# A change to a kernel

A Trainium2 kernel in raw Bass. Each change is traced through the code before it is run; then its result is given, and at the end why.

## The inputs

From the reference program:

~~~python
D_MODEL = 1024
BATCH = 1
SEQ = 512
DEPTH = 1
CHUNK = 64
N_MEM = 256
RWKV_WIDTH = D_MODEL // 2
RWKV_HEAD = 64
RWKV_HEADS = RWKV_WIDTH // RWKV_HEAD
LORA_W = 32
LORA_A = 32
LORA_G = 96
LNX_EPS = 64e-5
SWA_WIDTH = D_MODEL - RWKV_WIDTH
SWA_HEAD = 64
SWA_Q_HEADS = SWA_WIDTH // SWA_HEAD
SWA_KV_HEADS = 2
SWA_REP = SWA_Q_HEADS // SWA_KV_HEADS
WINDOW = 128
WIN_CHUNKS = WINDOW // CHUNK
WIN = WIN_CHUNKS * CHUNK
N_BUCKETS = 32
MAX_DISTANCE = 128
MEM_HEADS = 4
MEM_HEAD = D_MODEL // MEM_HEADS
N_KEYS = 128
N_EXPERTS = N_KEYS * N_KEYS
PEER_HEADS = 8
PEER_TOPK = 16
PEER_DKEY = 256
PEER_HALF = PEER_DKEY // 2
PEER_BLOCK = 128
RMS_EPS = 1e-6
NEG_INF = -1e30
RWKV_SPLITS = (RWKV_WIDTH, RWKV_WIDTH, RWKV_WIDTH, LORA_W, LORA_A, LORA_G)
RWKV_COLS = sum(RWKV_SPLITS)
SWA_Q_COLS = SWA_Q_HEADS * SWA_HEAD
SWA_KV_COLS = SWA_KV_HEADS * SWA_HEAD
SWA_COLS = SWA_Q_COLS + 2 * SWA_KV_COLS
IN_COLS = RWKV_COLS + SWA_COLS
~~~

The reference program's inputs, by name, type and shape:

~~~text
x: float32 [1, 512, 1024]
mem: float32 [1, 256, 1024]
g_mix: float32 [1, 1024]
w_in: float32 [1, 1024, 2464]
mu_shift: float32 [1, 1696]
w0: float32 [1, 512]
w_up: float32 [1, 32, 512]
a0: float32 [1, 512]
a_up: float32 [1, 32, 512]
g_up: float32 [1, 96, 512]
k_k: float32 [1, 512]
k_a: float32 [1, 512]
r_k: float32 [1, 8, 64]
lnx_w: float32 [1, 512]
lnx_b: float32 [1, 512]
sinks: float32 [1, 8]
rel_bias: float32 [32, 8]
w_out: float32 [1, 1024, 1024]
g_mem: float32 [1, 1024]
g_memkv: float32 [1, 1024]
w_mq: float32 [1, 1024, 1024]
w_mkv: float32 [1, 1024, 2048]
w_mo: float32 [1, 1024, 1024]
g_ffn: float32 [1, 1024]
w_pq: float32 [1, 1024, 2048]
sub_keys: float32 [1, 8, 2, 128, 128]
expert_u: float32 [1, 16384, 1024]
expert_v: float32 [1, 16384, 1024]
g_final: float32 [1024]
~~~

## The kernel

This version passes the check below. Parts that the changes do not touch are left out, as marked.

~~~python
from contextlib import ExitStack, contextmanager
import concourse.bass as bass
import numpy as np
from concourse import mybir
F32 = mybir.dt.float32
F32R = mybir.dt.float32r
U32 = mybir.dt.uint32
ALU = mybir.AluOpType
ACT = mybir.ActivationFunctionType
AX = mybir.AxisListType.X
P = 128
D = 1024
KD = D // P
T = 512
NT = T // P
# ... lines 16 to 19 left out
HD = 64
CH = 64
# ... lines 22 to 26 left out
BUCKETS = 32
MH, MHD = 4, 256
TOPK = 16
NKEYS = 128
PH = 8
RMS_EPS = 1e-6
# ... lines 33 to 41 left out
C_GMIX, C_GMEM, C_GKV = 42, 50, 58
N_PAR = 66
C_OMU, C_OKA = 66, 80
# ... lines 45 to 53 left out
N_MK, N_MV, N_WO, N_MQ, N_MO = 4, 4, 4, 4, 4
S_MK = N_IN
S_MV = S_MK + N_MK
S_WO = S_MV + N_MV
S_MQ = S_WO + N_WO
S_MO = S_MQ + N_MQ
N_SLABS = S_MO + N_MO
# ... lines 61 to 63 left out
    def at(self, col, *dims):
        n = int(np.prod(dims))
        v = self.t[:, col:col + n]
        if len(dims) == 2:
            v = v.rearrange("p (a b) -> p a b", b=dims[1])
        if len(dims) == 3:
            v = v.rearrange("p (a b c) -> p a b c", b=dims[1], c=dims[2])
        return v
class Memory:
    def __init__(self, nc, arena, start):
        at = Arena(arena).at
        def rounded(name, col, *dims):
            return nc.alloc_sbuf_tensor_at(name, [P, *dims], F32R, offset=start + 4 * col)[...]
        def parts(name, hi, lo):
            return tuple([rounded(f"{name}_{part}{k}", c + T * k, T) for k in range(KD)]
                         for part, c in (("hi", hi), ("lo", lo)))
        self.con = at(0, N_CON)
        self.par = at(N_CON, N_PARX)
# ... lines 82 to 88 left out
        self.w_lo = [rounded(f"w_lo{i}", col + KD * T + i * SLAB, SLAB) for i in range(NSLAB)]
        base = col + KD * T + NSLAB * SLAB
        big = NF * T
        self.ident = self.con[:, K_ID:K_ID + P]
# ... lines 93 to 125 left out
        self.w_hi_mix = [rounded("w_hi_mix0", b[16] + KD * T, SLAB), rounded("w_hi_mix1", b[9], SLAB)]
        self.xin = at(b[6], NT, D)
        self.xsq = at(b[8], D)
        self.hid0 = at(b[14], D)
        self.qT = at(b[8], NF, T)
        self.kpad = at(b[15], 2, 2, T)
        self.vs = at(b[16] + KD * T + SLAB, NT, P)
        self.vT = at(b[16] + KD * T + SLAB + T, T)
        self.bias = at(b[10] + SLAB - big, HEADS, KEYS)
        self.pb = at(b[11], HEADS, 256)
        self.pt = at(b[12], 4, 4, P)
        self.kmT = at(b[0], KD, NMEM)
        self.vm = at(b[1], 2, D)
        self.memx = at(b[13], 2, D)
        self.memT = at(b[12], KD, NMEM)
# ... lines 141 to 147 stand in the diff
        self.qmT = at(b[10], KD, T)
        self.pm = [at(b[8] + 1024 * i, NT, NMEM) for i in range(2)]
        self.pmT = [at(b[13], 2, T), at(b[9], 2, T)]
        self.square = at(b[12], D)
        self.oT = parts("oT", 1792, b[14])
        w = base - NSLAB * SLAB
        assert w == 1792 + KD * T
        self.htok = at(1792, NT, D)
        self.tT = at(w, KD, T)
        self.pslab = [at(b[12 + i] + 1024, KD, P) for i in range(2)]
        self.skT = at(b[6], 2 * PH, NKEYS)
        self.gf = at(b[7], D)
        self.gff = at(b[7] + D, D)
        self.x2 = self.x1
        self.ring = [at(b[i], 2 * D) for i in (0, 1, 4, 5, 8, 9, 10, 11)]
# ... lines 163 to 191 left out
def chain(eng, sem):
    n = [0]
    def link(ins):
        n[0] += 1
        ins.then_inc(sem, 1)
        eng.wait_ge(sem, n[0])
# ... lines 198 to 225 left out
def high_part(act, S, slabs, w_hi, n, base):
# ... lines 227 to 230 left out
    act.activation(w_hi[n % 2][:, 0:whole.shape[1]], whole, ACT.Copy).then_inc(S["w_hi"], 1)
def low_parts(pool, S, slabs, w_hi, w_lo, first, last, base):
    for n in range(first, last):
        whole = slabs[n][0]
        pool.wait_ge(S["w_hi"], n - base + 1)
        width = whole.shape[1]
        pool.tensor_tensor(w_lo[n % NSLAB][:, 0:width], whole, w_hi[n % 2][:, 0:width].bitcast(F32),
                           ALU.subtract).then_inc(S["w_lo"], 1)
# ... lines 239 to 244 left out
def block_mix(nc, m, ps, S, dram, slabs):
    proj_act = 7
    with nc.Block() as block:
        @block.sync
        def _(sp):
            for t in range(NT):
                sp.dma_start(m.xin[:, t, :], dram["x"][t * P:(t + 1) * P, :]).then_inc(S[f"x_in{t}"], 16)
            sp.dma_start(m.con, dram["con"]).then_inc(S["con"], 16)
            sp.dma_start(m.par[:, 0:N_PAR], dram["par"]).then_inc(S["par"], 16)
            load_slabs(sp, S, slabs, 0, NSLAB)
            sp.dma_start(m.bias, dram["bias"]).then_inc(S["bias"], 16)
            sp.dma_start(m.sinks, dram["sinks"].to_broadcast([P, HEADS])).then_inc(S["bias"], 16)
            sp.wait_ge(S["zeros"], 1)
            sp.dma_start(m.lora_w[0:LW, :], dram["lora"][0:LW, :]).then_inc(S["lora"], 16)
            sp.dma_start(m.lora_a[LW:LW + LA, :], dram["lora"][LW:LW + LA, :]).then_inc(S["lora"], 16)
            sp.dma_start(m.gup[0:LG, :], dram["g_up"]).then_inc(S["lora"], 16)
            sp.dma_start(m.memx, dram["mem"].rearrange("(t p) d -> p t d", p=P)).then_inc(S["mem_in"], 16)
            load_slabs(sp, S, slabs, NSLAB, N_IN + NSLAB)
        @block.gpsimd
        def _(pool):
            low_parts(pool, S, slabs, m.w_hi_mix, m.w_lo, 0, 1, 0)
            pool.wait_ge(S["w_lo"], 1)
# ... lines 267 to 284 left out
        def _(pe):
            pe.wait_ge(S["con"], 16)
            pe.wait_ge(S["xn"], NT)
# ... lines 288 to 298 left out
            def project(n, slab, w, lo):
                hi = m.w_hi_mix[slab % 2][:, 0:KD * w].rearrange("p (k c) -> p k c", k=KD)
                low = m.w_lo[slab % NSLAB][:, 0:KD * w].rearrange("p (k c) -> p k c", k=KD)
                pe.wait_ge(S["w_lo"], slab + 1)
# ... lines 303 to 359 left out
        def _(act):
            for t in range(NT):
                act.wait_ge(S[f"x_in{t}"], 16)
                act.activation(m.xsq, m.xin[:, t, :], ACT.Square, accum_out=m.stat[:, t:t + 1]).then_inc(S["ss"], 1)
                act.wait_ge(S["ss"], t + 1)
            high = lambda n: high_part(act, S, slabs, m.w_hi_mix, n, 0)
            act.wait_ge(S["var"], 1)
            act.activation(m.stat[:, 4:8], m.stat[:, 4:8], ACT.Sqrt).then_inc(S["rstd"], 1)
            high(0)
            act.wait_ge(S["par"], 16)
            for k in range(KD):
# ... lines 371 to 373 left out
                act.activation(m.hT[0][k], ps[:, k, :], ACT.Copy,
                               scale=m.par[:, C_GMIX + k:C_GMIX + k + 1]).then_inc(S["hT_a"], 1)
            act.wait_ge(S["mem_in"], 16)
            for t in range(2):
                act.wait_ge(S["ss"], NT + t)
                act.activation(m.hid0, m.memx[:, t, :], ACT.Square, accum_out=m.stat[:, 56 + t:57 + t]).then_inc(S["ss"], 1)
            act.wait_ge(S["var"], 2)
            act.activation(m.stat[:, 58:60], m.stat[:, 58:60], ACT.Sqrt).then_inc(S["rstd"], 1)
            for n in range(proj_act):
# ... lines 383 to 385 left out
                elif n < 6:
                    for e in range(2):
                        half = slice(HD * e, HD * (e + 1))
# ... lines 389 to 395 left out
            def unshifted(n, dst, rows, c):
                act.wait_ge(S["proj_ps"], n + 1)
                act.activation(dst, ps[0:rows, n % 2, :], ACT.Copy,
                               scale=m.par[0:rows, C_OMU + c:C_OMU + c + 1]).then_inc(S["part"], 1)
# ... lines 400 to 403 left out
            act.activation(m.vs, ps[:, 4, :].rearrange("p (t v) -> p t v", t=NT), ACT.Copy).then_inc(S["vs"], 1)
            for t in range(NT):
                lo = P if t == 0 else CH
                act.wait_ge(S["negm"], t + 1)
                for h in range(HEADS):
                    act.activation(m.pb[:, h, lo:256], m.pb[:, h, lo:256], ACT.Exp, bias=m.stat[:, 16 + h:17 + h],
                                   accum_out=m.stat[:, 24 + h:25 + h])
# ... lines 411 to 416 left out
                for j in range(4):
# ... lines 418 to 422 left out
                    act.activation(w[:, :, c:2, :], v[:, :, c:2, :], ACT.Copy).then_inc(S["pt"], 1)
        @block.vector
        def _(dve):
            link = chain(dve, S["dve_mix"])
            dve.wait_ge(S["ss"], NT)
            link(dve.tensor_scalar(m.stat[:, 8:12], m.stat[:, 0:4], 1.0 / D, RMS_EPS, ALU.mult, ALU.add))
            dve.reciprocal(m.stat[:, 4:8], m.stat[:, 8:12]).then_inc(S["var"], 1)
# ... lines 430 to 447 left out
            parts = [0]
# ... lines 449 to 484 left out
def block_rwkv(nc, m, ps, S, dram, slabs):
# ... lines 486 to 510 left out
    with nc.Block() as block:
# ... lines 512 to 519 left out
        def _(pe):
# ... lines 521 to 563 left out
            for n in range(N_MV):
                w = weights(S_MV + n, 4)
                half, ks = n // 2, n % 2
# ... lines 567 to 592 left out
            def unit(t, q, step, level):
                g, x, xt, y = m.g[q], m.x[q], m.xt[q], m.y[q]
                if step == "scores":
# ... lines 596 to 598 left out
                    for e in range(2):
                        for k, a in enumerate((m.aa, m.k)):
                            for c, odd in ((0, 0), (1, 1), (1, 0), (0, 1)):
                                h = 4 * q + 2 * e + odd
                                tok = T * (h // 2) + P * t + CH * c
# ... lines 604 to 703 left out
        def _(act):
            act.activation(m.wa[0:LW, :], m.wa[0:LW, :], ACT.Tanh).then_inc(S["lora_in"], 1)
            act.activation(m.gd[0:LG, :], m.gd[0:LG, :], ACT.Sigmoid).then_inc(S["lora_in"], 1)
            for n in range(3 * NF):
                f, kind = n // 3, n % 3
                act.wait_ge(S["lora_ps"], n + 1)
                if kind < 2:
                    c = (C_W0, C_A0)[kind] + f
                    act.activation((m.sg, m.aa)[kind][:, f, :], ps[:, n % 4, :], ACT.Sigmoid,
                                   bias=m.par[:, c:c + 1]).then_inc(S["lora_out"], 1)
                else:
                    act.activation(m.gg[:, f, :], ps[:, n % 4, :], ACT.Copy).then_inc(S["lora_out"], 1)
            for b in range(0, KD // 2, 2):
                act.wait_ge(S["memT_ps"], b + 1)
                for e in range(2):
                    k = 2 * b + e
                    last = act.activation(m.memT[:, k, :], ps[:, 4 + b, 256 * e:256 * (e + 1)], ACT.Copy,
                                          scale=m.par[:, C_GKV + k:C_GKV + k + 1])
                last.then_inc(S["memT_a"], 1)
            for f in range(NF):
                act.wait_ge(S["kk_raw"], f + 1)
                act.activation(m.t1[:, f, :], m.kk[:, f, :], ACT.Square).then_inc(S["kk2"], 1)
            def keys_out(n):
                act.wait_ge(S["km_ps"], n + 1)
                act.activation(m.km0[:, n, :], ps[:, 4 + n % 2, 0:NMEM], ACT.Copy).then_inc(S["km"], 1)
            for f in range(NF):
                act.wait_ge(S["nrm_ps"], f + 1)
                act.activation(m.en[:, f, :], ps[:, 6 + f % 2, :], ACT.Sqrt).then_inc(S["nrm"], 1)
# ... lines 732 to 735 left out
            act.activation(m.sg, m.sg, ACT.Exp, scale=-DECAY).then_inc(S["eprev"], 1)
            act.wait_ge(S["kk_n"], 1)
            act.activation(m.en, m.ll, ACT.Exp, scale=DECAY).then_inc(S["eneg"], 1)
            act.wait_ge(S["eneg"], 1)
            act.activation(m.ll, m.ll, ACT.Exp, scale=-DECAY).then_inc(S["epos"], 1)
            for half in range(2):
                act.wait_ge(S["vm_ps"], 2 * half + 2)
                act.activation(m.vm0[:, :, 512 * half:512 * (half + 1)], ps[:, 2 * half:2 * half + 2, :],
                               ACT.Copy).then_inc(S["vm"], 1)
            for n in range(0, 4 * NT, 2):
                act.wait_ge(S["tok_ps"], n + 1)
                act.activation((m.at_, m.kt, m.vt, m.bt)[n // NT][:, n % NT, :], ps[:, n % 4, :],
                               ACT.Copy).then_inc(S["tok_a"], 1)
            act.wait_ge(S["spill"], 32)
            def unit(t, q, step, level):
                if step == "turn":
                    act.wait_ge(S[f"x_ps{q}"], (LEVELS - 1) * t + 1)
                    act.activation(m.x[q], ps[:, bank(q, 2), :].rearrange("p (a b) -> p a b", a=4),
                                   ACT.Copy).then_inc(S[f"x{q}"], 1)
                elif step == "join":
                    act.wait_ge(S[f"y_ps{q}"], (LEVELS - 1) * t + level)
                    act.activation(m.y[q], ps[:, bank(q, 0), :].rearrange("p (a b) -> p a b", a=4),
                                   ACT.Copy).then_inc(S[f"y{q}"], 1)
                    if level > 1:
                        act.wait_ge(S[f"xt_ps{q}"], (LEVELS - 1) * t + level - 1)
                        act.activation(m.xt[q], ps[:, bank(q, 1), :].rearrange("p (a b) -> p a b", a=4),
                                       ACT.Copy).then_inc(S[f"xt{q}"], 1)
                elif step == "grow" and level == LEVELS - 1:
                    act.wait_ge(S[f"w1_ps{q}"], t + 1)
                    act.activation(m.w1[q], ps[:, bank(q, 2), 0:4 * HD].rearrange("p (a b) -> p a b", a=4),
                                   ACT.Copy).then_inc(S[f"w1{q}"], 1)
                elif step == "solve":
                    act.wait_ge(S[f"gu_ps{q}"], t + 1)
                    act.activation(m.y[q], ps[:, bank(q, 0), :].rearrange("p (a b) -> p a b", a=4),
                                   ACT.Copy).then_inc(S[f"gu{q}"], 1)
                elif step == "apply":
                    for c in range(2):
                        act.wait_ge(S[f"m_ps{q}"], 2 * t + c + 1)
                        act.activation(m.dd[:, 2 * q:2 * q + 2, 2 * t + c, :],
                                       ps[:, bank(q, 1 + c), P:2 * P].rearrange("p (a b) -> p a b", a=2),
                                       ACT.Copy).then_inc(S[f"d_out{q}"], 1)
            def slip(t, i):
                if i == 2:
                    act.wait_ge(S["oc"], t + 1)
                    act.activation(m.sq, m.ob, ACT.Square).then_inc(S["sq"], 1)
                    act.wait_ge(S["lnv"], t + 1)
                    act.activation(m.stat[:, 8:16], m.stat[:, 8:16], ACT.Sqrt).then_inc(S["lnr"], 1)
                elif i == 3:
                    act.wait_ge(S["ln_ps"], t + 1)
                    for f in range(NF):
                        last = act.activation(m.yT[:, f, P * t:P * (t + 1)], ps[:, 7, P * f:P * (f + 1)], ACT.Identity,
                                              scale=m.par[:, C_LW + f:C_LW + f + 1], bias=m.par[:, C_LB + f:C_LB + f + 1])
# ... lines 788 to 802 left out
        def _(dve):
            link = chain(dve, S["dve_rwkv"])
# ... lines 805 to 816 left out
            for f in range(NF):
                dve.wait_ge(S["lora_out"], 3 * f + 1)
                dve.tensor_tensor_scan(m.ll[:, f, :], m.at_[:, 0, :], m.sg[:, f, :], 0.0, ALU.mult,
                                       ALU.add).then_inc(S["scan"], 1)
            dve.wait_ge(S["scan"], NF)
            dve.tensor_tensor(m.sg, m.ll, m.sg, ALU.subtract).then_inc(S["lprev"], 1)
# ... lines 823 to 858 left out
            def unit(t, q, step, level):
                if step == "scores":
# ... lines 861 to 868 left out
                    dve.tensor_tensor(m.xt[q], m.xt[q], spread(m.ident, 1, 4), ALU.add).then_inc(S[f"xt{q}"], 1)
                elif step == "grow":
                    n = (LEVELS - 1) * t + level
                    if level < LEVELS - 1:
                        dve.wait_ge(S[f"x_ps{q}"], n + 1)
                        dve.tensor_tensor(m.x[q], m.x[q], ps[:, bank(q, 2), :].rearrange("p (a b) -> p a b", a=4),
                                          ALU.add).then_inc(S[f"x{q}"], 1)
                    else:
                        dve.wait_ge(S[f"xt_ps{q}"], n)
                        dve.tensor_tensor(m.xt[q], m.xt[q], ps[:, bank(q, 1), :].rearrange("p (a b) -> p a b", a=4),
                                          ALU.add).then_inc(S[f"xt{q}"], 1)
                elif step == "apply":
                    dve.wait_ge(S[f"o_ps{q}"], t + 1)
                    f = slice(2 * q, 2 * q + 2)
                    tok = slice(P * t, P * (t + 1))
# ... lines 884 to 886 left out
                    for c in range(2):
                        dve.wait_ge(S[f"m_ps{q}"], 2 * t + c + 1)
                        dve.wait_ge(S[f"d_out{q}"], 2 * t + c + 1)
                        dve.tensor_tensor(m.mt[:, f, 2 * t + c, :], m.mt[:, f, 2 * t + c, :],
                                          ps[:, bank(q, 1 + c), 0:P].rearrange("p (a b) -> p a b", a=2),
                                          ALU.add).then_inc(S[f"m_out{q}"], 1)
            def slip(t, i):
                mu, var, rs = m.stat[:, 0:8], m.stat[:, 16:24], m.stat[:, 8:16]
                tok = slice(P * t, P * (t + 1))
                if i < 2:
                    c = 2 * t + i
                    dve.wait_ge(S["state_ps"], c + 1)
                    dve.tensor_tensor(m.state[:, c + 1, :, :], ps[:, 6, 0:256].rearrange("p (a b) -> p a b", a=4),
                                      m.dd[:, :, c, :], ALU.add).then_inc(S["state"], 1)
                elif i == 2:
# ... lines 902 to 906 left out
                    link(last)
                    link(dve.tensor_reduce(mu, m.ob, AX, ALU.add))
                    link(dve.tensor_scalar(mu, mu, 1.0 / HD, None, ALU.mult))
                    dve.tensor_tensor(m.ob, m.ob, spread(mu, 2, HD), ALU.subtract).then_inc(S["oc"], 1)
                    dve.wait_ge(S["sq"], t + 1)
                    link(dve.tensor_reduce(var, m.sq, AX, ALU.add))
                    link(dve.tensor_scalar(var, var, 1.0 / HD, LNX_EPS, ALU.mult, ALU.add))
                    dve.reciprocal(rs, var).then_inc(S["lnv"], 1)
                    dve.wait_ge(S["lnr"], t + 1)
                    dve.tensor_tensor(m.ob, m.ob, spread(rs, 2, HD), ALU.mult).then_inc(S["ln"], 1)
                else:
                    dve.wait_ge(S["ya"], t + 1)
                    y = m.yT[:, 0:NF, tok]
                    link(dve.tensor_tensor(y, y, m.bon[:, :, tok], ALU.add))
                    dve.tensor_tensor(y, y, m.gg[:, :, tok], ALU.mult).then_inc(S["ya_out"], 1)
# ... lines 922 to 933 stand in the diff
            sp.dma_start(m.vm.rearrange("p a b -> p (a b)"), dram["vm_spill"]).then_inc(S["km_in"], 16)
            sp.dma_start(m.gff, dram["g_ffn"].to_broadcast([P, D])).then_inc(S["peer_in"], 16)
            sp.dma_start(m.skT, dram["sub_keys"]).then_inc(S["peer_in"], 16)
            sp.dma_start(m.gf, dram["g_final"].to_broadcast([P, D])).then_inc(S["peer_in"], 16)
            load_slabs(sp, S, slabs, S_MQ + NSLAB, N_SLABS)
            for p in range(2):
                sp.dma_start(m.pslab[p], dram["w_pq"][:, 1024 * p:1024 * (p + 1)]).then_inc(S[f"pq_in{p}"], 16)
        @block.tensor
        def _(pe):
            def weights(n, k):
                pe.wait_ge(S["w_lo"], n - S_WO)
                return [v[:, 0:2048].rearrange("p (k c) -> p k c", k=k)
                        for v in (m.w_hi_mem[n % 2], m.w_lo[n % NSLAB])]
            def rows_product(first, count, src, banks, sem):
                for n in range(count):
                    half, ks = n // 2, n % 2
                    whole = first + n == S_WO
                    if whole:
                        slab_landed(pe, S, S_WO)
                        w = m.slab[S_WO % NSLAB][:, 0:2048].rearrange("p (k c) -> p k c", k=4)
                    else:
                        w = weights(first + n, 4)
                        if first + n == S_WO + 1:
                            pe.wait_ge(S["y_lo"], KD)
                    for t in range(NT):
                        for k in range(4):
                            o = ps[:, banks[half] + t, :]
                            start, stop = ks == 0 and k == 0, ks == 1 and k == 3
                            tok = slice(P * t, P * (t + 1))
                            if whole:
                                last = pe.matmul(o, m.yT[:, 4 * ks + k, tok], w[:, k, :], start=start, stop=stop)
# ... lines 965 to 989 stand in the diff
            def scores(h):
                for t in range(NT):
                    if h > 1:
                        pe.wait_ge(S["mexp"], NT * (h - 1))
                    for k in range(2):
                        last = pe.matmul(ps[:, 2 * (h % 2) + t // 2, NMEM * (t % 2):NMEM * (t % 2 + 1)],
                                         m.qmT[:, 2 * h + k, P * t:P * (t + 1)], m.kmT[:, 2 * h + k, :],
                                         start=(k == 0), stop=(k == 1))
                    if t % 2 == 1:
                        last.then_inc(S["ml_ps"], 1)
# ... lines 1000 to 1026 left out
            rows_product(S_MO, N_MO, m.oT, (0, 4), "mo_ps")
            for t in range(NT):
                pe.wait_ge(S["htok"], t + 1)
                for k in range(KD):
                    last = pe.transpose(ps[:, 2 * t + k // 4, P * (k % 4):P * (k % 4 + 1)],
                                        m.htok[:, t, P * k:P * (k + 1)], m.ident)
                last.then_inc(S["tT_ps"], 1)
        @block.gpsimd
        def _(pool):
            low_parts(pool, S, slabs, m.w_hi_mem, m.w_lo, S_WO + 1, N_SLABS, S_WO + 1)
        @block.scalar
        def _(act):
# ... lines 1039 to 1054 stand in the diff
                if n % 2 == 1:
                    high(S_MQ + 2 + n // 2)
            def exps(h):
                if h > 1:
                    act.wait_ge(S["pmT_ps"], h - 1)
                for t in range(NT):
                    n = NT * h + t
                    act.wait_ge(S["mmax"], n // 2 + 1)
                    act.activation(m.pm[h % 2][:, t, :], ps[:, 2 * (h % 2) + t // 2, NMEM * (t % 2):NMEM * (t % 2 + 1)],
                                   ACT.Exp, bias=m.stat[:, 16 + n:17 + n], scale=MEM_SCALE,
                                   accum_out=m.stat[:, 32 + n:33 + n]).then_inc(S["mexp"], 1)
            exps(0)
            exps(1)
            for h in range(MH):
# ... lines 1069 to 1071 left out
                act.activation(m.pmT[h % 2], ps[:, 4:6, :], ACT.Copy).then_inc(S["pmT"], 1)
                if h + 2 < MH:
                    exps(h + 2)
            high(S_MO + 2)
            high(S_MO + 3)
            def turned(t):
                act.wait_ge(S["tT_ps"], t + 1)
                act.activation(m.tT[:, 0:4, P * t:P * (t + 1)], ps[:, 2 * t, :].rearrange("p (k q) -> p k q", k=4),
                               ACT.Copy).then_inc(S["tT_a"], 1)
            for t in range(NT):
# ... lines 1082 to 1088 stand in the diff
            turned(NT - 2)
            turned(NT - 1)
# ... lines 1091 to 1099 stand in the diff
            for k in range(KD):
# ... lines 1101 to 1120 stand in the diff
                    dve.wait_ge(S["ml_ps"], n + 1)
                    top = m.stat[:, 16 + 2 * n:18 + 2 * n]
                    link(dve.tensor_reduce(top, ps[:, 2 * (h % 2) + i, :].rearrange("p (t c) -> p t c", t=2), AX, ALU.max))
                    dve.tensor_scalar(top, top, -MEM_SCALE, None, ALU.mult).then_inc(S["mmax"], 1)
            def probabilities(h):
                for t in range(NT):
                    n = NT * h + t
                    dve.wait_ge(S["mexp"], n + 1)
                    link(dve.reciprocal(m.stat[:, 32 + n:33 + n], m.stat[:, 32 + n:33 + n]))
                    dve.tensor_scalar(m.pm[h % 2][:, t, :], m.pm[h % 2][:, t, :], m.stat[:, 32 + n:33 + n], None,
                                      ALU.mult).then_inc(S["pm"], 1)
            def outputs(h):
# ... lines 1133 to 1135 left out
                link(last)
                for e in range(2):
                    last = dve.tensor_tensor(m.oT[1][2 * h + e], ps[:, 6 + e, :], m.oT[0][2 * h + e].bitcast(F32),
                                             ALU.subtract)
                last.then_inc(S["oT"], 1)
            maxima(0)
            maxima(1)
            probabilities(0)
            dve.wait_ge(S["qm"], KD)
            for h in range(MH + 1):
                if h + 2 < MH:
                    maxima(h + 2)
                if h + 1 < MH:
# ... lines 1149 to 1166 stand in the diff
                dve.wait_ge(S["tT_ps"], t + 1)
# ... lines 1168 to 1174 stand in the diff
                if t > 1:
                    turned(t - 2)
            normed(NT - 1)
            turned(NT - 2)
            turned(NT - 1)
CHOICE_AT = (1, 2, 5, 6)
GATES_AT = 5
# ... lines 1182 to 1186 left out
def block_peer(nc, m, ps, S, dram, out):
    ss, rstd = m.stat[:, 0:4], m.stat[:, 4:8]
# ... lines 1189 to 1191 left out
    with nc.Block() as block:
        @block.sync
        def _(sp):
            with sp.Fori(1, PH) as h:
                for p in range(2):
                    col = sp.snap(2048 * h + 1024 * p)
                    sp.wait_ge(S["q_ps"], 2 * h + p - 1)
                    sp.dma_start(m.pslab[p], dram["w_pq"][:, bass.ds(col, 1024)]).then_inc(S[f"pq_in{p}"], 16)
# ... lines 1200 to 1204 left out
        def _(pool):
            pool.memset(m.small[:, 32:34], 0.0).then_inc(S["pool_in"], 1)
            pool.wait_ge(S["pool_in"], 1)
            with pool.Fori(0, PH) as h:
                for t in range(NT):
                    for k in range(TOPK):
                        if k == 0:
                            pool.wait_ge(S["idx"], NT * h + t + 1)
                        if k % 2 == 0:
                            pool.wait_ge(S["pool_in"], per_head // 2 * h + TOPK // 2 * t + k // 2 + 1)
                            pool.wait_ge(S["slot_free"], per_head * h + TOPK * t + k + 2)
                            pool.tensor_tensor(m.small[:, 34:35], m.small[:, 32:33], m.small[:, 33:34],
                                               ALU.add).then_inc(S["pool_in"], 1)
# ... lines 1218 to 1220 left out
        def _(pe):
# ... lines 1222 to 1240 left out
            for first, tok in ((True, slice(0, P)), (False, slice(P, T))):
                for p in range(2):
# ... lines 1243 to 1246 left out
                    last.then_inc(S["q0_ps" if first else "q_ps"], 1)
# ... lines 1248 to 1274 left out
        def _(act):
            def query(head, p):
# ... lines 1277 to 1279 left out
                act.activation(m.qp[:, p, :], ps[:, 4 + p, :], ACT.Copy).then_inc(S["q"], 1)
            def key_scores(head):
# ... lines 1282 to 1284 left out
                act.activation(m.sc.rearrange("p (a t) b -> p a (t b)", a=2), ps[:, 6:8, :],
                               ACT.Copy).then_inc(S["sc"], 1)
            def gates(head, t):
                act.wait_ge(S["top"], NT * head + t + 1)
                act.activation(m.gate[:, t, :], m.cv, ACT.Exp, bias=m.small[:, 0:1],
                               accum_out=m.small[:, 1:2]).then_inc(S["gexp"], 1)
            for p in range(2):
                act.wait_ge(S["q0_ps"], p + 1)
                act.activation(m.qp[:, p, 0:P], ps[:, 4 + p, 0:P], ACT.Copy).then_inc(S["q0"], 1)
            act.wait_ge(S["sc0_ps"], 1)
            act.activation(m.sc[:, 0, :], ps[:, 6, 0:256], ACT.Copy).then_inc(S["sc0"], 1)
            for p in range(2):
                act.wait_ge(S["q_ps"], p + 1)
                act.activation(m.qp[:, p, P:T], ps[:, 4 + p, P:T], ACT.Copy).then_inc(S["q"], 1)
# ... lines 1299 to 1301 left out
            act.activation(m.sc[:, 2:4, :], ps[:, 7, :].rearrange("p (t b) -> p t b", t=2), ACT.Copy).then_inc(S["sc"], 1)
            for t in range(1, AHEAD):
                gates(0, t)
            def body(h, more):
                for t in range(NT):
                    for g in range(TOPK // 2):
# ... lines 1308 to 1312 left out
                        for k in (2 * g, 2 * g + 1):
                            act.wait_ge(S["slot_free"], per_head * h + TOPK * t + k + 1 + credits - 4)
                            act.activation(m.diag[:, k % 4, :], m.ident, ACT.Copy,
                                           scale=m.hid[:, TOPK * t + k:TOPK * t + k + 1]).then_inc(S["diag"], 1)
# ... lines 1317 to 1325 left out
            for t in range(NT):
                act.wait_ge(S["x3"], t + 1)
                act.activation(m.xs, m.x2[:, t, :], ACT.Square, accum_out=ss[:, t:t + 1]).then_inc(S["ss3"], 1)
                act.wait_ge(S["ss3"], t + 1)
                act.wait_ge(S["var3"], 1 + t)
                act.activation(rstd[:, t:t + 1], rstd[:, t:t + 1], ACT.Sqrt).then_inc(S["rstd3"], 1)
        @block.vector
        def _(dve):
            dve.nop().then_inc(S["slot_free"], credits)
            dve.nop().then_inc(S["acc_free"], 2)
            link = chain(dve, S["dve_peer"])
# ... lines 1337 to 1360 left out
            def place(head, t):
# ... lines 1362 to 1367 left out
                dve.scalar_tensor_tensor(m.idx[:, t, :], m.i12[:, 0, :], float(NKEYS), m.i12[:, 1, :], ALU.mult,
                                         ALU.add).then_inc(S["idx"], 1)
# ... lines 1370 to 1375 left out
            def add(h, t):
                dve.wait_ge(S["slot_free"], per_head * h + TOPK * (t + 1) + credits)
                dve.tensor_tensor(m.x2[:, t, :], m.x2[:, t, :],
                                  ps[:, 2 * (t % 2):2 * (t % 2) + 2, :].rearrange("p a b -> p (a b)"),
                                  ALU.add).then_inc(S["acc_free"], 1)
# ... lines 1381 to 1402 left out
            for t in range(NT):
# ... lines 1404 to 1407 left out
                link(dve.tensor_scalar(rstd[:, t:t + 1], ss[:, t:t + 1], 1.0 / D, RMS_EPS, ALU.mult, ALU.add))
                dve.reciprocal(rstd[:, t:t + 1], rstd[:, t:t + 1]).then_inc(S["var3"], 1)
                dve.wait_ge(S["rstd3"], 1 + t)
                dve.scalar_tensor_tensor(m.x2[:, t, :], m.x2[:, t, :], rstd[:, t:t + 1], m.gf, ALU.mult,
                                         ALU.mult).then_inc(S["final"], 1)
MIX_SIGNALS = (
    "w_hi w_lo vs_ps vs zeros mem_in x_in0 x_in1 x_in2 x_in3 con par par2 bias pad ss var rstd xn hT_ps hT_a hT_d proj_ps proj_a proj_d part lg_ps "
    "lg_free negm exps probs pt_ps pt pv_ps pv dve_mix")
RWKV_SIGNALS = (
    "km_ps vm_ps memT_ps memT_a memT_d km vm lora_in lora_ps lora_out kk_raw kk2 nrm_ps nrm scan lprev eprev eneg epos kk_n bon_in bon_ps bon tok_in tok_ps "
    "tok_a tok_d state state_ps out_ps oc sq lnv lnr ln ln_ps ya ya_out dve_rwkv "
# ... lines 1419 to 1425 stand in the diff
    "var3 rstd3 top gexp dot gelu hid x3 choose dve_peer " + " ".join(f"ring{i}" for i in range(8)))
def program(nc, dram, out, debug=None):
    with ExitStack() as ctx:
        arena = ctx.enter_context(nc.sbuf_tensor("arena", [P, COLS], F32))
        start = nc.sbuf_base - 4 * COLS
        ps = ctx.enter_context(nc.psum_tensor("ps", [P, 8, 512], F32))
        m = Memory(nc, arena, start)
# ... lines 1433 to 1435 left out
        at = 0
        for n, (_, w) in enumerate(SLABS_IN):
            slabs.append((m.slab[n % NSLAB][:, 0:KD * w], dram["w_in"][:, at:at + KD * w]))
            at += KD * w
        for name, count in (("w_mk", N_MK), ("w_mv", N_MV), ("w_out", N_WO), ("w_mq", N_MQ), ("w_mo", N_MO)):
# ... lines 1441 to 1454 left out
def t5_buckets():
    import math
    rel = np.arange(KEYS)[None, :] - CH - np.arange(P)[:, None]
    half, exact = BUCKETS // 2, BUCKETS // 4
# ... lines 1459 to 1483 left out
def lay_out(i):
# ... lines 1485 to 1492 left out
    col = lambda v: v.reshape(-1, P).T
    mu = a["mu_shift"][0]
    pad = np.zeros(P, np.float32)
    par = np.concatenate([col(a[n][0].reshape(-1)) for n in ("w0", "a0", "k_k", "k_a", "r_k", "lnx_w", "lnx_b")]
                         + [col(mu[:r]), col(np.concatenate([mu[r:r + 64], pad[:64]])),
                            col(np.concatenate([mu[r + 64:], pad[:P - LG]]))]
                         + [col(a[n][0]) for n in ("g_mix", "g_mem", "g_memkv")], 1)
    mkv = a["w_mkv"][0]
    d = {
        "x": a["x"].reshape(T, D), "mem": a["mem"].reshape(NMEM, D), "con": constants(), "par": par,
        "w_in": np.concatenate([by_columns(order, 256), by_columns(odd, 288), by_columns(w[:, :r], 256)], 1),
        "bias": a["rel_bias"][t5_buckets()].transpose(0, 2, 1), "sinks": a["sinks"],
        "lora": np.concatenate([a["w_up"][0], a["a_up"][0]], 0), "g_up": a["g_up"][0],
        "w_mk": by_columns(mkv[:, :D], 256), "w_mv": by_rows(mkv[:, D:], 2), "w_out": by_rows(a["w_out"][0], 2),
# ... lines 1507 to 1513 stand in the diff
    return {n: nc.dram_tensor(n, (P, 2 * D), F32, kind="Internal").ap() for n in ("km_spill", "vm_spill")}
def kernel(**inputs):
    import concourse.bacc as bacc
    from concourse.bass_utils import run_bass_kernel_spmd
    nc = bacc.Bacc("TRN2", target_bir_lowering=False, num_devices=1)
    arrays = lay_out(inputs)
    dram = {n: nc.dram_tensor(n, a.shape, mybir.dt.from_np(a.dtype), kind="ExternalInput").ap()
            for n, a in arrays.items()}
    out = nc.dram_tensor("out", (T, D), F32, kind="ExternalOutput").ap()
    dram |= spills(nc)
    program(nc, dram, out)
    r = run_bass_kernel_spmd(nc, [arrays], core_ids=[0])
    return r.results[0]["out"].reshape(1, T, D)
~~~

## The check

Each version is built for the chip and then run in the instruction-level simulator with its race detector on. The run must end, and the outputs must be finite and agree with the reference within bounds. A version can fail by a data race, a semaphore race, a deadlock, NaN or inf, wrong values, a read of memory that it has not written, or a refusal by the build. The simulator fills memory that was never written with NaN and refuses most reads of bytes that still belong to an earlier tile. The race detector takes semaphore waits and drains, with what follows from them, as order. Queue order serves between TensorE's matmuls and transposes, except in the row-tile case below; on another engine it does not order a compute instruction's write after an earlier compute instruction's read, whatever the distance. It also counts as data races, when nothing orders them, two engines on one PSUM bank and 32-partition quadrant, reads included; two matmuls from different row tiles of one tiling mode into one bank and quadrant; and two Pool instructions in which different Q7 cores both read or both write the same 16 partitions, the cores being counted from each operand's start partition. A wait on an engine's compute instruction covers its earlier compute instructions. Most reads of SBUF or PSUM bytes last written under another tensor's name are refused, padding included.

## Change 1, to the kernel above

~~~diff
--- before.py
+++ after.py
@@ -141,7 +141,8 @@
         self.km0 = at(u + 2 * big, KD, NMEM)
         self.vm0 = at(u + 2 * big + 2048, 2, D)
         self.x1 = at(b[2], NT, D)
-        self.mT = parts("mT", 1792, b[4])
+        self.mT = [rounded("mT_hi", 1792, KD, T), rounded("mT_lo", b[4], KD, T)]
+        self.gm = at(b[13], D)
         self.y_parts = parts("y", b[10], b[8])
         self.w_hi_mem = [rounded(f"w_hi_mem{i}", b[16] + 2048 * i, 2048) for i in range(2)]
         self.xn = at(b[8], NT, D)
@@ -922,12 +923,13 @@
             walk(unit, slip)
 def block_memory(nc, m, ps, S, dram, slabs):
     ss, rstd = m.stat[:, 0:8], m.stat[:, 8:16]
-    def column(v, k, c):
-        return m.par[:, c + k:c + k + 1]
+    def turned_bank(t):
+        return (4 + 2 * t) % 8
     with nc.Block() as block:
         @block.sync
         def _(sp):
             sp.dma_start(m.x1, dram["x"].rearrange("(t p) d -> p t d", p=P)).then_inc(S["x1_in"], 16)
+            sp.dma_start(m.gm, dram["g_mem"].to_broadcast([P, D])).then_inc(S["x1_in"], 16)
             load_slabs(sp, S, slabs, S_WO + NSLAB, S_MQ + NSLAB)
             sp.wait_ge(S["spill"], 32)
             sp.dma_start(m.kmT.rearrange("p a b -> p (a b)"), dram["km_spill"]).then_inc(S["km_in"], 16)
@@ -965,25 +967,24 @@
                             else:
                                 last = split_matmul(pe, o, [v[4 * ks + k][:, tok] for v in src],
                                                     [v[:, k, :] for v in w], start, stop)
-                        if first + n == N_SLABS - 1:
-                            last.then_inc(S["x2_ps"], 1)
-                    if first + n < N_SLABS - 1:
-                        last.then_inc(S[sem], 1)
+                        if n == count - 1 and t < NT - 1:
+                            last.then_inc(S[f"{sem}_t"], 1)
+                    last.then_inc(S[sem], 1)
             rows_product(S_WO, N_WO, m.y_parts, (4, 0), "wo_ps")
-            pe.wait_ge(S["x1"], 2 * NT)
-            pe.wait_ge(S["xn2"], NT)
-            for k in range(KD):
-                for t in range(NT):
-                    last = pe.transpose(ps[:, k, P * t:P * (t + 1)], m.xn[:, t, P * k:P * (k + 1)], m.ident)
+            for t in range(NT):
+                pe.wait_ge(S["xn2"], t + 1)
+                for k in range(KD):
+                    last = pe.transpose(ps[:, turned_bank(t) + k // 4, P * (k % 4):P * (k % 4 + 1)],
+                                        m.xn[:, t, P * k:P * (k + 1)], m.ident)
                 last.then_inc(S["mT_ps"], 1)
-            pe.wait_ge(S["mT_d"], KD)
+            pe.wait_ge(S["mT_d"], NT)
             for n in range(KD):
                 w = weights(S_MQ + n // 2, KD)
                 if n >= 2:
                     pe.wait_ge(S["qm"], n - 1)
                 for k in range(KD):
                     last = split_matmul(pe, ps[:, 4 + n % 2, :], [v[:, k, P * (n % 2):P * (n % 2 + 1)] for v in w],
-                                        [v[k] for v in m.mT], k == 0, k == KD - 1)
+                                        [v[:, k, :] for v in m.mT], k == 0, k == KD - 1)
                 last.then_inc(S["mq_ps"], 1)
             pe.wait_ge(S["qm"], KD)
             pe.wait_ge(S["km_in"], 32)
@@ -1039,16 +1040,24 @@
             for k in range(KD):
                 act.activation(m.y_parts[0][k], m.yT[:, k, :], ACT.Copy).then_inc(S["y_hi"], 1)
             high = lambda n: high_part(act, S, slabs, m.w_hi_mem, n, S_WO + 1)
-            for n in range(S_WO + 1, S_MQ + 2):
+            for n in range(S_WO + 1, S_MQ + 1):
                 high(n)
+            def mT_high(t):
+                act.wait_ge(S["mT_ps"], t + 1)
+                b = turned_bank(t)
+                act.activation(m.mT[0][:, :, P * t:P * (t + 1)], ps[:, b:b + 2, :].rearrange("p b (k q) -> p (b k) q", q=P),
+                               ACT.Copy).then_inc(S["mT_a"], 1)
             for t in range(NT):
                 act.wait_ge(S["x1"], NT + t + 1)
-                act.activation(m.xn[:, t, :], m.x1[:, t, :], ACT.Square, accum_out=ss[:, t:t + 1]).then_inc(S["ss2"], 1)
-            act.wait_ge(S["var2"], 1)
-            act.activation(rstd[:, 0:4], rstd[:, 0:4], ACT.Sqrt).then_inc(S["rstd2"], 1)
-            for k in range(KD):
-                act.wait_ge(S["mT_ps"], k + 1)
-                act.activation(m.mT[0][k], ps[:, k, :], ACT.Copy, scale=column(m, k, C_GMEM)).then_inc(S["mT_a"], 1)
+                act.activation(m.square, m.x1[:, t, :], ACT.Square, accum_out=ss[:, t:t + 1]).then_inc(S["ss2"], 1)
+                act.wait_ge(S["ss2"], t + 1)
+                if t > 1:
+                    mT_high(t - 2)
+                act.wait_ge(S["var2"], t + 1)
+                act.activation(rstd[:, t:t + 1], rstd[:, t:t + 1], ACT.Sqrt).then_inc(S["rstd2"], 1)
+            mT_high(NT - 2)
+            mT_high(NT - 1)
+            high(S_MQ + 1)
             for n in range(KD):
                 act.wait_ge(S["mq_ps"], n + 1)
                 act.activation(m.qmT[:, n, :], ps[:, 4 + n % 2, :], ACT.Copy).then_inc(S["qm"], 1)
@@ -1082,7 +1091,7 @@
                 act.wait_ge(S["x2"], NT + t + 1)
                 act.activation(m.square, m.x1[:, t, :], ACT.Square, accum_out=ss[:, t:t + 1]).then_inc(S["ss2"], 1)
                 act.wait_ge(S["ss2"], NT + t + 1)
-                act.wait_ge(S["var2"], 2 + t)
+                act.wait_ge(S["var2"], NT + t + 1)
                 act.activation(rstd[:, t:t + 1], rstd[:, t:t + 1], ACT.Sqrt).then_inc(S["rstd2"], 1)
                 if t > 1:
                     turned(t - 2)
@@ -1091,9 +1100,11 @@
         @block.vector
         def _(dve):
             link = chain(dve, S["dve_mem"])
-            def inverse(n):
-                link(dve.tensor_scalar(rstd[:, 0:n], ss[:, 0:n], 1.0 / D, RMS_EPS, ALU.mult, ALU.add))
-                dve.reciprocal(rstd[:, 0:n], rstd[:, 0:n]).then_inc(S["var2"], 1)
+            def inverse(n, t):
+                dve.wait_ge(S["ss2"], n + 1)
+                link(dve.tensor_scalar(rstd[:, t:t + 1], ss[:, t:t + 1], 1.0 / D, RMS_EPS, ALU.mult, ALU.add))
+                dve.reciprocal(rstd[:, t:t + 1], rstd[:, t:t + 1]).then_inc(S["var2"], 1)
+                dve.wait_ge(S["rstd2"], n + 1)
             def residual(half, t, bank, done):
                 v = m.x1[:, t, 512 * half:512 * (half + 1)]
                 dve.tensor_tensor(v, v, ps[:, bank + t, :], ALU.add).then_inc(done, 1)
@@ -1101,20 +1112,32 @@
                 dve.wait_ge(S["y_hi"], k + 1)
                 dve.tensor_tensor(m.y_parts[1][k], m.yT[:, k, :], m.y_parts[0][k].bitcast(F32),
                                   ALU.subtract).then_inc(S["y_lo"], 1)
-            dve.wait_ge(S["x1_in"], 16)
-            for half in range(2):
-                dve.wait_ge(S["wo_ps"], 2 * half + 2)
-                for t in range(NT):
-                    residual(half, t, (4, 0)[half], S["x1"])
-            dve.wait_ge(S["ss2"], NT)
-            inverse(4)
-            dve.wait_ge(S["rstd2"], 1)
-            for t in range(NT):
-                dve.tensor_scalar(m.xn[:, t, :], m.x1[:, t, :], rstd[:, t:t + 1], None, ALU.mult).then_inc(S["xn2"], 1)
-            for k in range(KD):
-                dve.wait_ge(S["mT_a"], k + 1)
-                dve.scalar_tensor_tensor(m.mT[1][k], ps[:, k, :], column(m, k, C_GMEM),
-                                         m.mT[0][k].bitcast(F32), ALU.mult, ALU.subtract).then_inc(S["mT_d"], 1)
+            dve.wait_ge(S["x1_in"], 32)
+            def normed_x1(t):
+                inverse(t, t)
+                if t == 2:
+                    dve.wait_ge(S["wo_ps"], N_WO)
+                dve.scalar_tensor_tensor(m.xn[:, t, :], m.x1[:, t, :], rstd[:, t:t + 1], m.gm, ALU.mult,
+                                         ALU.mult).then_inc(S["xn2"], 1)
+            def mT_low(t):
+                dve.wait_ge(S["mT_a"], t + 1)
+                b = turned_bank(t)
+                tok = slice(P * t, P * (t + 1))
+                dve.tensor_tensor(m.mT[1][:, :, tok], ps[:, b:b + 2, :].rearrange("p b (k q) -> p (b k) q", q=P),
+                                  m.mT[0][:, :, tok].bitcast(F32), ALU.subtract).then_inc(S["mT_d"], 1)
+            dve.wait_ge(S["wo_ps"], 2)
+            for t in range(NT):
+                residual(0, t, 4, S["x1"])
+            for t in range(NT):
+                dve.wait_ge(*((S["wo_ps_t"], t + 1) if t < NT - 1 else (S["wo_ps"], N_WO)))
+                residual(1, t, 0, S["x1"])
+                if t > 0:
+                    normed_x1(t - 1)
+                if t > 1:
+                    mT_low(t - 2)
+            normed_x1(NT - 1)
+            mT_low(NT - 2)
+            mT_low(NT - 1)
             def maxima(h):
                 for i in range(NT // 2):
                     n = 2 * h + i
@@ -1149,18 +1172,14 @@
                     probabilities(h + 1)
                 if h > 0:
                     outputs(h - 1)
-            dve.wait_ge(S["x1"], 2 * NT)
             dve.wait_ge(S["mo_ps"], 2)
             for t in range(NT):
                 residual(0, t, 0, S["x2"])
             dve.wait_ge(S["peer_in"], 48)
             def normed(t):
-                dve.wait_ge(S["ss2"], NT + t + 1)
-                link(dve.tensor_scalar(rstd[:, t:t + 1], ss[:, t:t + 1], 1.0 / D, RMS_EPS, ALU.mult, ALU.add))
-                dve.reciprocal(rstd[:, t:t + 1], rstd[:, t:t + 1]).then_inc(S["var2"], 1)
-                dve.wait_ge(S["rstd2"], 2 + t)
+                inverse(NT + t, t)
                 if t == 2:
-                    dve.wait_ge(S["x2_ps"], NT)
+                    dve.wait_ge(S["mo_ps"], N_MO)
                 dve.scalar_tensor_tensor(m.htok[:, t, :], m.x1[:, t, :], rstd[:, t:t + 1], m.gff, ALU.mult,
                                          ALU.mult).then_inc(S["htok"], 1)
             def turned(t):
@@ -1168,7 +1187,7 @@
                 dve.tensor_copy(m.tT[:, 4:8, P * t:P * (t + 1)],
                                 ps[:, 2 * t + 1, :].rearrange("p (k q) -> p k q", k=4)).then_inc(S["tT_d"], 1)
             for t in range(NT):
-                dve.wait_ge(S["x2_ps"], t + 1)
+                dve.wait_ge(*((S["mo_ps_t"], t + 1) if t < NT - 1 else (S["mo_ps"], N_MO)))
                 residual(1, t, 4, S["x2"])
                 if t > 0:
                     normed(t - 1)
@@ -1419,7 +1438,7 @@
     + " ".join(f"{n}{q}" for q in range(2) for n in (
         "score_ps score xt xt_ps x_ps x bl y_ps y w1_ps w1 gu_ps gu o_ps o_out m_ps m_out d_out").split()))
 MEMORY_SIGNALS = (
-    "x2_ps htok tT_ps tT_a tT_d w_hi w_lo y_hi y_lo wo_ps mq_ps mo_ps x1_in km_in x1 xn2 mT_ps mT_a mT_d qm mexp ml_ps "
+    "wo_ps_t mo_ps_t htok tT_ps tT_a tT_d w_hi w_lo y_hi y_lo wo_ps mq_ps mo_ps x1_in km_in x1 xn2 mT_ps mT_a mT_d qm mexp ml_ps "
     "pm pmT_ps pmT oT oT_ps ss2 var2 rstd2 mmax x2 dve_mem")
 PEER_SIGNALS = (
     "q0_ps q0 sc0_ps sc0 q_ps q final stored pool_in idx slot_free sc_ps sc acc_free diag ss3 "
@@ -1507,7 +1526,7 @@
         "w_mq": by_columns(a["w_mq"][0], 256), "w_mo": by_rows(a["w_mo"][0], 2),
         "w_pq": by_columns(a["w_pq"][0], P), "sub_keys": a["sub_keys"][0].reshape(16, NKEYS, P).transpose(2, 0, 1),
         "experts": np.concatenate([a["expert_u"][0], a["expert_v"][0]], 1),
-        "g_ffn": a["g_ffn"], "g_final": a["g_final"].reshape(1, D),
+        "g_mem": a["g_mem"], "g_ffn": a["g_ffn"], "g_final": a["g_final"].reshape(1, D),
     }
     return {n: np.ascontiguousarray(v) for n, v in d.items()}
 def spills(nc):
~~~

### Trace

1. Hunks in order.
- Memory: `mT` becomes two [P, KD, T] F32R tensors at columns 1792 and b[4], and `gm` (1024 columns) is added at b[13].
- `block_memory` helper: `turned_bank(t)` gives 4, 6, 0, 2.
- SP: a second DMA increments `x1_in`.
- PE: `rows_product` increments `{sem}_t` for t = 0..2 of its last slab and `sem` after every slab. Transposes go token tile by token tile, waiting `xn2` t+1. `mT_d` is awaited at NT, and operands are `v[:, k, :]`.
- ACT: `high(S_MQ + 1)` moves later, squares go to `m.square` (b[12]), the Sqrt is per tile, and `mT_high` is added.
- ACT later: `var2` is awaited at NT+t+1.
- DVE: `inverse(n, t)`, `normed_x1` and `mT_low` are new, and `x1_in` is awaited at 32.
- DVE later: the `x1` wait is removed, and `mo_ps`/`mo_ps_t` replace `x2_ps`.
- Signals: `x2_ps` goes out, two names come in. `lay_out` gains `g_mem`.

2. Shapes and names of mT. `parts` placed piece k at c + 512k, so one [P, 8, 512] tensor covers the same 4096 columns. ACT writes `m.mT[0][:, :, P*t:P*(t+1)]` and DVE the same slice of `m.mT[1]`; after t = 0..3 every byte is written under mT_hi and mT_lo. PE reads `v[:, k, :]` under those names after `mT_d` 4. The source `ps[:, b:b + 2, :].rearrange("p b (k q) -> p (b k) q", q=P)` has bank step 512 = 4·128, so (b k) merges into 8 steps of 128: [P, 8, 128] on both sides. Chunk k was transposed to bank b + k//4 at column 128(k%4), which is the same index.

3. Is gm there before it is read, and is its place free? It is DMAed from `dram["g_mem"]`, added to `lay_out` in the way of `g_ffn`; `a[n][0]` in `par` shows a leading axis of one. DVE waits `x1_in` 32, the full total of both DMAs, so a partial fill cannot pass. b[13]..+1024 is later `pmT[0]`, written by ACT after the `qm` chain, thus after the normed reads; `pslab[1]` begins at b[13]+1024. The lines placing `yT` are left out. A `yT` at b[12] is excluded by `pt` and `memx` in the mix block, but its column is not printed, so a small doubt remains. The square at b[12] is written only after `x1` 5, which follows every PE read of `yT`.

4. Can xn overwrite y_lo while PE still reads it? xn at b[8] lies on y_lo: xn[t] covers y_lo[2t] and y_lo[2t+1]. In `rows_product`, n=2 reads pieces 0..3 and n=3 reads 4..7. `normed_x1(0)` runs after `wo_ps_t` 2, an increment at n=3, so n=2 has completed (matmuls complete in program order). xn[0] and xn[1] touch pieces 0..3 only. For t = 2, `dve.wait_ge(S["wo_ps"], N_WO)` stands before the write to pieces 4, 5; t = 3 follows. The hazard is real, and that line answers it.

5. Semaphore counts. The t-increment has `t < NT - 1`, the slab increment hits the t = 3 matmul, so no instruction is incremented twice. `wo_ps` ends at 4 and `wo_ps_t` at 3; DVE waits 1, 2, 3 and then `wo_ps` 4. `mo_ps` now reaches 4, which `normed(2)` and the last residual use. No printed wait names `x2_ps` any longer.

6. PSUM by bank. Half 0 uses banks 4..7, half 1 banks 0..3. `residual(1, 0)` reads bank 0 after n=3, t=0, when PE is at bank 1 or later. Transposes for t=0 and t=1 write banks 4..7 after `xn2` 1 and 2; all `residual(0, ·)` reads precede that on DVE. For t=2 they write 0, 1 after `xn2` 3: `normed_x1(2)` is called in trip 3 after `residual(1, 3)`, so banks 0..3 have been read. t=3 writes 2, 3 after `xn2` 4. ACT reads a pair after `mT_ps` t+1, DVE after `mT_a` t+1, so those two never share a pair unordered. The mq matmuls retake 4, 5 after `mT_d` 4. The two engines on one bank and quadrant that the Trainium skill's PSUM page forbids are thus kept apart.

7. Deadlock, by hand. DVE: x1 = 4, then 5; trip 1 gives x1 = 6, then waits `ss2` 1. ACT has squared tile 0 and waits `var2` 1; DVE gives it; ACT gives `rstd2` 1; xn2 = 1. Trip 2: x1 = 7, `normed_x1(1)` likewise, then `mT_low(0)` waits `mT_a` 1. ACT at t=2: x1 7 met, ss2 = 3, `mT_high(0)` waits `mT_ps` 1, which needs only xn2 1; mT_a = 1; then ACT waits `var2` 3. Trip 3: x1 = 8, `inverse(2, 2)` meets ss2 3, var2 = 3, and so on; `mT_low(1)` waits mT_a 2, given by ACT at t=3 before its `var2` 4 wait. After the loop `normed_x1(3)` gives var2 4. The tail `mT_high(2)`, `mT_high(3)` feeds `mT_low`. No cycle.

8. Weights. The body of `high_part` is left out. `high(S_MQ)` still precedes the squares; `high(S_MQ + 1)` comes before the mq loop, whose n=0, 1 use only S_MQ. `high(S_MQ + 2)` still comes after it, so the order of n is kept and `w_lo` counts hold.

9. Same-engine order on DVE. `normed_x1(t)` reads x1[t] after `ss2` t+1, and ACT squared after `x1` NT+t+1, so the residual write is ordered. rstd[t]: tensor_scalar is linked, reciprocal goes through `var2`, Sqrt through `rstd2` t+1. In the second phase rstd[t] is rewritten after an earlier DVE read; that read went out as xn2, through PE, ACT and `mT_a` back to DVE, so it is ordered. The second residual writes x1[t] after `mo_ps` 2, far behind xn2, so the removed `x1` wait leaves nothing open. On ACT, successive writes of `m.square` are separated by `act.wait_ge(S["ss2"], t + 1)`; phase two counts NT+t+1 agree on both engines.

10. Legality and values. `mT_low` takes one PSUM and one SBUF input, and the normed instruction takes two SBUF inputs starting at partition 0. g_mem moves from a column scale after the transpose to a row scale before it: the same product, and the hi/lo split is still exact from PSUM.

11. No fault was found. The riskiest new access is xn written over y_lo while wo still runs; the `t == 2` wait on `wo_ps` N_WO closes it. Unseen placement of `yT` against `gm` is the remaining doubt. The forecast is a pass.

Verdict before the run: it passes the check (chance of passing: 84 in 100).

### Result

The version passed the check.

## Why change 1 passed

A near version deadlocked:

~~~text
DeadlockException: Deadlock detected!
simulate(): machine quiescent with 52 timeline(s) still parked — deadlock:
  core 0 I-4018: parked on SemWait { wait: SyncWait { sync_type: semaphore, id: 119, ant_name: Some("memory_mq_ps"), wait_mode: sem_ge_imm, wait_value: Some(2), wait_reg: None }, receive_overhead_ns: 0 }
  core 0 I-4215: parked on SemWait { wait: SyncWait { sync_type: semaphore, id: 124, ant_name: Some("memory_xn2"), wait_mode: sem_ge_imm, wait_value: Some(3), wait_reg: None }, receive_overhead_ns: 29 }
~~~

From that version to this one:

~~~diff
--- before.py
+++ after.py
@@ -926,6 +926,4 @@
     def turned_bank(t):
         return (4 + 2 * t) % 8
-    def column(v, k, c):
-        return m.par[:, c + k:c + k + 1]
     with nc.Block() as block:
         @block.sync
@@ -1054,8 +1052,8 @@
                 act.activation(m.square, m.x1[:, t, :], ACT.Square, accum_out=ss[:, t:t + 1]).then_inc(S["ss2"], 1)
                 act.wait_ge(S["ss2"], t + 1)
+                if t > 1:
+                    mT_high(t - 2)
                 act.wait_ge(S["var2"], t + 1)
                 act.activation(rstd[:, t:t + 1], rstd[:, t:t + 1], ACT.Sqrt).then_inc(S["rstd2"], 1)
-                if t > 1:
-                    mT_high(t - 2)
             mT_high(NT - 2)
             mT_high(NT - 1)
~~~

The likeliest break was the in-order coupling of ACT and DVE. In DVE trip 2, `mT_low(0)` waits for `mT_a` 1 before trip 3 reaches `inverse(2, 2)`, the only source of `var2` 3. ACT must therefore issue `mT_high(0)` before it waits for `var2` 3. The passing code does so: `mT_high(t - 2)` stands ahead of `act.wait_ge(S["var2"], t + 1)`.

The near version has it after the Sqrt. At t = 2 ACT waits for `var2` 3 while DVE waits for `mT_a` 1, which only ACT can give. `xn2` then stops at 2, matching I-4215, parked on `memory_xn2` at 3: the PE wait before transposing tile 2. The wait of I-4018 for `memory_mq_ps` 2 is downstream: no mq product can run before `mT_d` 4. Its issuer is likely in left-out lines, since ACT is held earlier. The message shows neither `var2` nor `mT_a`, so that pair is derived from the code.

The deciding rule comes from the code: each engine's stream executes its waits in order, so a signal another engine needs must precede the wait that depends on it. The dropped `column` helper is inert. A chip run is not run.

The trace in hindsight. Step 7 decided it: it ran both streams and found that "`mT_high(0)` waits `mT_ps` 1, which needs only xn2 1; mT_a = 1; then ACT waits `var2` 3", the very order that the near version reverses. Its counts recompute: x1 4 to 8, `xn2` 2 before `mT_low(0)`, `var2` 3 from trip 3. Steps 4 and 6 recount correctly too: pieces 0..3 and 4..7, bank pairs 4, 6, 0, 2.

No forecast of the trace is proved false, but steps 4 and 11 credit the wrong line: the `t == 2` wait on `wo_ps` N_WO is redundant, since DVE has already waited for that value in trip 3, before `residual(1, t, 0, S["x1"])` and `normed_x1(2)`. Step 3's exclusion of `yT` from b[12] rests on a guess, the placement being left out; step 8 rests on the left-out body of `high_part`. The pass settles for the simulator that `gm` there harms nothing.

To carry over. When a batched exchange between two in-order engines is split into per-tile steps, check for each trip that every signal the other engine needs is issued before the wait that the other engine can only satisfy later.
